# A change to a kernel

A Trainium2 kernel in raw Bass. Each change is traced through the code before it is run; then its result is given, and at the end why.

## The inputs

From the reference program:

~~~python
D_MODEL = 1024
BATCH = 1
SEQ = 256
DEPTH = 2
GRID_W = 64
CTX_LEN = 256
D_MIX = 1024
HEAD_DIM = 64
EPS = 1e-6
A_GROUPS = 4
A_WIDTH = A_GROUPS * HEAD_DIM
CHUNK = 128
B_HEADS = 8
B_KV_HEADS = 2
B_GROUP = B_HEADS // B_KV_HEADS
B_WIDTH = B_HEADS * HEAD_DIM
B_KV_WIDTH = B_KV_HEADS * HEAD_DIM
Q_BLOCK = 128
ATTN_SCALE = HEAD_DIM ** -0.5
ROPE_THETA = 10000.0
HALF_ROT = HEAD_DIM // 2
ROPE_FREQS = HALF_ROT // 2
C_HEADS = 4
C_WIDTH = C_HEADS * HEAD_DIM
M_CHUNK = 128
F_BIAS_LO = 3.0
F_BIAS_HI = 6.0
SPLIT_SIZES = (A_WIDTH, A_WIDTH, A_WIDTH,
               B_WIDTH, B_KV_WIDTH, B_KV_WIDTH, B_WIDTH,
               C_WIDTH, C_WIDTH, C_WIDTH, C_WIDTH, C_WIDTH, 4 * C_HEADS)
D_IN = 3 * A_WIDTH + 2 * B_WIDTH + 2 * B_KV_WIDTH + 5 * C_WIDTH + 4 * C_HEADS
N_MIXERS = 2
N_A_LAYERS = (DEPTH + 1) // 2
N_B_LAYERS = DEPTH // 2
ATTN_SCALE_2 = HEAD_DIM ** -0.5
A_DILATED = ((128, 1), (512, 4), (2048, 16))
A_N_GROUPS = 3
B_HEADS_2 = D_MODEL // HEAD_DIM
def setup_inputs(seed=0):
    out = dict(first_inputs(seed))
    for name, value in second_inputs(seed + 1).items():
        if name != "x":
            out[name + "_2"] = value
    return out
def setup_inputs(seed=0):
    import zlib
    import numpy as np
    out = dict(_drawn_inputs(seed))
    spreads = {}
    factors = {'b_ada': 4.506,
     'g_norm': 5.502,
     'b_s': 8.0,
     'g_q': 8.0,
     'g_k': 8.0,
     'g_head': 8.0,
     'norm_mix_2': 8.0,
     'norm_ffn_2': 4.813,
     'rel_bias_2': 4.696,
     'a_q_norm_2': 8.0,
     'a_k_norm_2': 8.0,
     'b_f_bias_2': 8.0,
     'b_q_norm_2': 8.0,
     'b_k_norm_2': 8.0,
     'router_group_b_2': 7.751,
     'router_expert_b_2': 8.0}
    for name, (base, spread) in spreads.items():
        noise = np.random.default_rng([zlib.crc32(name.encode()), seed]).standard_normal(out[name].shape)
        drawn = base * np.exp(spread * noise) if base else spread * noise
        out[name] = __import__('jax').numpy.asarray(drawn.astype(out[name].dtype))
    for name, factor in factors.items():
        out[name] = (out[name] * factor).astype(out[name].dtype)
    return out
~~~

## The kernel

This version passes the check below. Parts that the changes do not touch are left out, as marked.

~~~python
from contextlib import ExitStack
import numpy as np
import concourse.bass as bass
from concourse import mybir
F32 = mybir.dt.float32
F32R = mybir.dt.float32r
ALU = mybir.AluOpType
ACT = mybir.ActivationFunctionType
AX = mybir.AxisListType
D = 1024
KB = D // 128
T = 4
LAT = (2, 3)
# ... lines 14 to 19 left out
D_IN = 3344
AU, AV, AZ, BQ, BK, BV, BZ, CQ, CK, CV, CO, CZ, CG = 0, 256, 512, 768, 1280, 1408, 1536, 2048, 2304, 2560, 2816, 3072, 3328
RING = 6
SLOT = 2048
GELU = 0.7978845608028654
N_EXP = 16
CONV = 3
FF = 256
PLACES = ((0,), (0, 1), (1,), (1,))
EXPERTS = [(s, e) for e in range(4) for s in (1, 0, 2, 3)]
MOE_UNITS = [(x, t) for x, (s, _) in enumerate(EXPERTS) for t in PLACES[s]]
MOE_ITEMS = [(0, 0), (0, 1)] + [it for x in range(1, N_EXP) for it in ((x, 0), (x, 1), (x - 1, 2))] + [(N_EXP - 1, 2)]
# ... lines 32 to 46 left out
def max_steps(group):
    t0, blocks, _ = group
# ... lines 49 to 94 left out
def build(nc, A, out):
    es = ExitStack()
    with es:
        def sb(name, cols, rows=128):
# ... lines 99 to 101 left out
        X = sb("X", T * D).rearrange("p (t d) -> p t d", t=T)
        xt_at = nc.sbuf_base
        assert xt_at == ring_at + 4 * (RING * SLOT + T * D)
        XT = sb("XT", KB * 512).rearrange("p (k n) -> p k n", k=KB)
        p_at = nc.sbuf_base
        Pf = sb("P", T * D_IN)
        P = Pf.rearrange("p (t d) -> p t d", t=T)
# ... lines 109 to 116 left out
        def split(name, cols, at):
            return nc.alloc_sbuf_tensor_at(name, [128, cols], F32R, offset=at)[:, :]
        WP = split("WP", CONV * 2 * SLOT, p_at).rearrange("p (c s n) -> p c s n", c=CONV, s=2)
        XP = split("XP", 2 * KB * 256, q_at).rearrange("p (s k n) -> p s k n", s=2, k=KB)
        HP = split("HP", 2 * 1024, acc_at).rearrange("p (s n) -> p s n", s=2)
        gr_at = nc.sbuf_base
        GRf = sb("GR", 2 * D)
        GR = GRf.rearrange("p (s d) -> p s d", s=2)
# ... lines 125 to 127 left out
        K = sb("K", NK)
# ... lines 129 to 132 left out
        M2 = sb("M2", 96).rearrange("p (l j) -> p l j", l=2)
        A1 = sb("A1", 32).rearrange("p (l s j) -> p l s j", l=2, s=2)
        A2 = sb("A2", 32).rearrange("p (l s j) -> p l s j", l=2, s=2)
# ... lines 136 to 140 left out
        RB = sb("RB", 40).rearrange("p (l d) -> p l d", l=2)
        RWf = sb("RW", 2 * KB * 20 + 16)
        RW = RWf[:, 0:2 * KB * 20].rearrange("p (l k d) -> p l k d", l=2, k=KB)
# ... lines 144 to 155 left out
        WB = [split(f"WB_{i}", 2048, at).rearrange("p (c s n) -> p c s n", c=2, s=2)
# ... lines 157 to 164 left out
        def bank(b, lo=0, hi=512):
            return ps[:, b * 512 + lo:b * 512 + hi]
        ident = K[:, K_ID:K_ID + 128]
        ones = K[:, K_ONE:K_ONE + 128]
        tri = [K[:, K_U:K_U + 128], K[:, K_L:K_L + 128]]
        mask = [K[:, K_MU:K_MU + 128], K[:, K_ML:K_ML + 128]]
        eps = K[:, K_EPS:K_EPS + 1]
# ... lines 172 to 176 left out
        ss, rstd = sm(4), sm(4)
# ... lines 178 to 188 left out
        warm = sm(1)
# ... lines 190 to 193 left out
        def S(name):
            if name not in sem:
                sem[name] = es.enter_context(nc.semaphore(name))
            return sem[name]
# ... lines 198 to 200 left out
        items = ring_items()
        for name in ("const_in", "rows_in", "rows_late", "x_in", "oh_in", "chain_dve", "chain_act", "pe_freed", "dve_freed",
# ... lines 203 to 209 stand in the diff
                     "groups", "perm_T", "perm_T_sb", "px", "px_act", "px_dve", "lf_abs", "lf_ln", "lf", "cums", "cums_sb", "x_tile", "gained", "moe_y", "yg", "y_rows", "logits_T", "logits_sb",
                     "args_exp", "vw", "kv", "states", "qk", "z", "z_T", "z_T_sb", "from_state", "inter", "num", "num_used"):
# ... lines 212 to 215 left out
            def up(self, name, k=1):
                self.n[name] = self.n.get(name, 0) + k
                return self.n[name]
# ... lines 219 to 226 left out
        def slot(n):
            return ring[:, (n % RING) * SLOT:(n % RING + 1) * SLOT]
        def item_ready(eng, n):
            eng.wait_ge(full[n % RING], 16 * fills[n])
# ... lines 231 to 249 left out
        for n, it in enumerate(flat):
# ... lines 251 to 259 left out
            first = len(it) < 5 or it[4] == 0
# ... lines 261 to 281 left out
                released.append(("outp", outs + tiles - 1 if it[2] == 0 else outs))
# ... lines 283 to 301 left out
        def conv_used(i, m):
            x, part = MOE_ITEMS[m]
            if part == 1:
# ... lines 305 to 311 stand in the diff
        @block.sync
        def _(sp):
# ... lines 314 to 342 left out
            while n < len(flat):
# ... lines 344 to 353 left out
                _, layer, x, part = flat[n]
# ... lines 355 to 372 left out
            for t in LAT:
                sp.wait_ge(S("x_tile"), X_MOE[1] - 3 + t)
                sp.dma_start(out[0, (t - 2) * 128:(t - 1) * 128, :], X[:, t, :]).then_inc(S("out_done"), 16)
# ... lines 376 to 382 left out
        O = X[:, 0:2, :].rearrange("p t (k n) -> p (t k) n", n=256)
        NCUM = split("NCUM", 384, q_at + 4 * 4608)
        CUM = Qf[:, 4992:5024].rearrange("p (t h) -> p t h", t=2)
        R = Pf[:, 12288:13056]
        GT = Pf[:, 13056:13088]
# ... lines 388 to 393 stand in the diff
        def released_block(q):
            ch, k = q // 8, q % 8
            return ("b_used", 7 * ch + k + 1) if k < 7 else ("proj", mixer_units(ch))
        def mixer_units(ch):
            first = "awin" if ch < 18 else "bwin"
# ... lines 399 to 404 left out
        rounded = split("rounded", 400, p_at + 4 * 12672)
        def win_block(q):
# ... lines 407 to 409 left out
            cols = slice((k % 4) * w, (k % 4) * w + w)
# ... lines 411 to 435 left out
        def forget_chunks():
            return [(kind, 1024 * a + 512 * h, (FQT[:, 4 * h:4 * h + 4, :], FKT[:, 4 * h:4 * h + 4, :],
                                                 FV[:, :, h, 64:1088].rearrange("p t (h n) -> p t h n", h=8)[:, :, :, 0:64])[a])
                    for a, kind in enumerate("qkv") for h in range(2)]
        def pool_block2(pool):
            def table(part, v, dst, sem_):
                pair, g = v // 3, v % 3
                base = hankel[part, g, 16 * g + 2 * pair:16 * g + 2 * pair + 2, :]
# ... lines 444 to 449 stand in the diff
                table(0, v, HBH[:, v], hk_hi[v])
            for v in range(4):
                table(1, v, HBL[:, v], hk_lo[v])
            for v in range(24):
                pool.wait_ge(S("scores"), UNITS_BLOCK1 + v + 1)
                if v + 6 < 24:
# ... lines 456 to 465 stand in the diff
                act.wait_ge(S("xt_dve"), 4 * n + 2 * half - 2)
                ks = slice(4 * half, 4 * half + 4)
                s_.activation(YP[:, 0, ks], XR[:, ks], ACT.Copy).then_inc(S("y_hi"), 1)
            def high_of(item_kind, chunks, first, n, k):
# ... lines 470 to 478 left out
                s_.activation(block_slot(q)[:, 0], w, ACT.Copy).then_inc(S("b_hi"), 1)
# ... lines 480 to 484 left out
            def qkv(item_kind, chunks, first, gain, beside=None):
                def high(n, k):
                    high_of(item_kind, chunks, first, n, k)
                def transposed(dst, col):
                    for t in range(2):
                        act.wait_ge(S("p2a"), c.up("p2a"))
                        s_.activation(dst[:, :, 128 * t:128 * t + 128],
                                      bank(4 + t).rearrange("p (a n) -> p a n", a=4), ACT.Identity,
                                      scale=G2[:, col:col + 1]).then_inc(S("a2p"), 1)
                def out(kind, dst, t):
                    if kind == "v":
                        evict(dst[:, t, :], lambda b: b)
                    else:
# ... lines 498 to 500 left out
                        s_.activation(Ef[:, 512 * t:512 * t + 512], bank(u % 4), ACT.Square).then_inc(S("evict"), 1)
                act.wait_ge(S("pv"), c.at("units"))
# ... lines 503 to 519 left out
            def dilated_attention(half):
                c.up("row_max", 12)
                for u in range(12):
                    cols = 384 if u % 3 == 0 else 256
                    s_.activation(PB2[:, u % 2, :, 0:cols], exponentials(u, cols), ACT.Exp).then_inc(S("probs"), 1)
                    if half == 0 and u >= 8:
                        high_of("awin", dilated_chunks(1), 9, 0, u - 8)
            def forget_attention():
# ... lines 528 to 531 left out
                for p in range(8):
                    x = exponentials(p, 384)
                    for i in range(2):
                        for b, cols in enumerate((slice(0, 256), slice(256, 384))):
# ... lines 536 to 544 stand in the diff
                        act.wait_ge(S("px"), 8 * i + 8)
                    if m >= CONV:
                        name, value = conv_used(i, m - CONV)
                        act.wait_ge(S(name), value)
                    s_.activation(WP[:, (m + 1) % CONV, 0], slot(first + m), ACT.Copy).then_inc(S("w_hi"), 1)
                def exponential(n):
                    from_dve()
                    s_.activation(R[:, 48:48 + n], R[:, 48:48 + n], ACT.Exp).then_inc(S("a2d"), 1)
                def sorted_tokens(half):
                    for k in range(4 * half, 4 * half + 4, 2):
                        act.wait_ge(S("px"), 8 * i + k + 1)
                        s_.activation(XT[:, k, 0:256], bank(k, 0, 256), ACT.Identity, scale=A2[:, i, 1, k:k + 1],
                                      bias=M2[:, i, 24 + k:25 + k]).then_inc(S("px_act"), 1)
                    act.wait_ge(S("px_act"), 4 * i + 2 * half + 2)
                    act.wait_ge(S("px_dve"), 4 * i + 2 * half + 2)
                    ks = slice(4 * half, 4 * half + 4)
                    s_.activation(XP[:, 0, ks], XT[:, ks, 0:256], ACT.Copy).then_inc(S("x_hi"), 1)
                exponential(8)
# ... lines 563 to 570 stand in the diff
                high(2)
                for x, (s, _) in enumerate(EXPERTS):
                    us = [(2 * (x % 2) + t, unit_moe(i, x, t)) for t in PLACES[s]]
# ... lines 574 to 595 left out
            act.wait_ge(S("pv"), c.at("units"))
# ... lines 597 to 599 left out
            def log_sigmoid():
                act.wait_ge(S("lf_abs"), 1)
                link(s_.activation(BB[:, 0:32], BB[:, 0:32], ACT.Exp, scale=-1.0))
                s_.activation(BB[:, 0:32], BB[:, 0:32], ACT.Ln, bias=ones[:, 0:1]).then_inc(S("lf_ln"), 1)
# ... lines 604 to 607 left out
        def dve_block2(dve, c, invert_rstd, link, to, tt, ts, from_act, from_pe, ada_ops, ada_cols, pending, mods, norm, row_max, split_max, columns_of, out_proj, v):
            def split_x(n, half):
                dve.wait_ge(S("y_hi"), 2 * n + half - 1)
                ks = slice(4 * half, 4 * half + 4)
                tt(YP[:, 1, ks], XR[:, ks], YP[:, 0, ks].bitcast(F32), ALU.subtract).then_inc(S("y_lo"), 1)
            def low_of(item_kind, chunks, first, n, k):
# ... lines 614 to 619 left out
                tt(b[:, 1], w, b[:, 0].bitcast(F32), ALU.subtract).then_inc(S("b_lo"), 1)
# ... lines 621 to 625 left out
            def qkv(item_kind, chunks, first, mod=None, beside={}):
                ops = iter(())
                def low(n, k):
                    low_of(item_kind, chunks, first, n, k)
                    next(ops, None)
# ... lines 631 to 667 left out
            def first_max(mx, hot, x, w):
                link(v.reduce_max(mx, x, AX.X))
                link(tt(hot, x, bc(mx, 4), ALU.is_equal))
# ... lines 671 to 679 stand in the diff
                    tt(b[:, 1], slot(first + m), b[:, 0].bitcast(F32), ALU.subtract).then_inc(S("w_lo"), 1)
                at = [56]
# ... lines 682 to 687 left out
                lg = R[:, 0:40].rearrange("p (t n) -> p t n", t=2)
# ... lines 689 to 697 left out
                c44 = pairs.rearrange("p (g h) -> p g h", g=4)
                pos2 = pos.rearrange("p (n t) -> p n t", n=2)
# ... lines 700 to 707 stand in the diff
                link(v.reduce_max(w, hot, AX.X))
                to("d2p", tt(hot, hot, bc(w, 4), ALU.is_equal))
                to("d2a", tt(p, lg[:, :, 0:4], bc(mx, 4), ALU.subtract))
# ... lines 711 to 727 left out
                link(tt(c44, rows(back, 4), bc(back, 4), ALU.is_gt))
                link(tt(c44, c44, rows(size, 4), ALU.mult))
                link(v.reduce_sum(start, c44, AX.X))
                link(tt(q, bank(3, 4, 12).rearrange("p (t g) -> p t g", t=2), rows(start, 2), ALU.add))
# ... lines 732 to 738 stand in the diff
                link(v.reciprocal(gw, sm_))
                first_max(v1, hot1, e4, w)
                link(v.scalar_tensor_tensor(e4, hot1, NEG, e4, ALU.mult, ALU.add))
                first_max(v2, hot2, e4, w)
                to("d2a", tt(R[:, 48:50], v2, v1, ALU.subtract))
                def sorted_tokens(half):
                    for k in range(4 * half + 1, 4 * half + 4, 2):
                        dve.wait_ge(S("px"), 8 * i + k + 1)
                        v.tensor_scalar(XT[:, k, 0:256], bank(k, 0, 256), A2[:, i, 1, k:k + 1], M2[:, i, 24 + k:25 + k],
                                        ALU.mult, ALU.add).then_inc(S("px_dve"), 1)
                    dve.wait_ge(S("x_hi"), 2 * i + half + 1)
# ... lines 750 to 757 stand in the diff
                from_act()
                link(ts(e1, R[:, 48:50], 1.0, op0=ALU.add))
# ... lines 760 to 772 left out
                def gated(place, n):
                    cols = slice(512 * n, 512 * n + 512)
                    tt(YG[:, place, cols], bank(4 + 2 * place + n), GR[:, 0, cols], ALU.mult).then_inc(S("yg"), 1)
                for x, (s, e) in enumerate(EXPERTS):
# ... lines 777 to 793 left out
                    if x == N_EXP - 2:
                        dve.wait_ge(S("gate_rows_sb"), c.up("gate_rows_sb"))
# ... lines 796 to 809 left out
                    to("x_tile", ins)
# ... lines 811 to 824 left out
            def finals(p, b):
                dve.wait_ge(S("pv"), c.at("pv"))
                link(v.reciprocal(RINV2, b[:, 256:512]))
                to("o_used", tt(O[:, p, :], b[:, 0:256], RINV2, ALU.mult))
            def dilated_attention(half):
# ... lines 830 to 855 left out
                for _ in ops:
                    pass
# ... lines 858 to 863 stand in the diff
                    row_step(p, 8, nm[:, p])
                dve.wait_ge(S("row_log"), c.up("row_log"))
                link(tt(NM2, NM2, RS2, ALU.subtract))
# ... lines 867 to 875 left out
                def out_of(p):
                    dve.wait_ge(S("pv"), c.at("pv"))
                    to("o_used", v.tensor_copy(O[:, p, :], bank(4 + p % 2, 0, 256)))
# ... lines 879 to 886 left out
            norm(LAT, lambda s: A2[:, 0, 0, :], lambda s: M2[:, 0, 0:8], dst=XR)
            entrance("awin", dilated_chunks(0), 0, 1)
            for half in range(2):
# ... lines 890 to 896 stand in the diff
            dve.wait_ge(S("evict"), c.up("evict", 2))
            f = FL.rearrange("p (t h) -> p t h", t=2)
            link(tt(f, f, rows(FB, 2), ALU.add))
# ... lines 900 to 904 left out
            def sums_of_log_sigmoid():
# ... lines 906 to 908 left out
                cums = bank(6, 0, 384)[0:16, :]
                link(v.tensor_copy(NCUM[0:16, :], cums))
# ... lines 911 to 917 stand in the diff
            def passes(dst, x, w, start, stop_):
                for n, (a, b) in enumerate(((0, 0), (0, 1), (1, 0))):
                    ins = mm(dst, x(a), w(b), start=(start and n == 0), stop=(stop_ and n == 2))
                return ins
            def qkv(item_kind, chunks, first, x, mod=False, beside={}):
# ... lines 923 to 927 left out
                for n in range(len(chunks)):
                    us = [c.up("proj") - 1 for _ in range(2)]
                    pe.wait_ge(S("evict"), us[1] - 3)
                    for k in range(8):
# ... lines 932 to 945 left out
                        if k == 5 and before in ("q", "k"):
                            pe.wait_ge(S("o_used"), c.at("o_used"))
# ... lines 948 to 959 left out
                pe.wait_ge(S("a2p"), c.at("a2p"))
            def out_part(kind, g_col):
# ... lines 962 to 968 stand in the diff
                        at = 20 * (KB * i + 4 * r + j)
                        ins = mm(bank(0, 0, 256)[32 * j:32 * j + 32, :], RWf[:, at:at + 32], XT[:, 4 * r + j, 256:512],
                                 start=(r == 0), stop=(r == 1))
# ... lines 972 to 980 left out
                for o, terms in ((bank(3, 0, 4), ((ones, 0), (ones, 1))), (bank(3, 4, 8), ((tri[0], 0),)),
                                 (bank(3, 8, 12), ((ones, 0), (tri[0], 1)))):
                    for n, (a, t) in enumerate(terms):
                        ins = mm(o, a, hot[t], start=(n == 0), stop=(n + 1 == len(terms)))
# ... lines 985 to 996 stand in the diff
                    for t in range(2):
                        ins = tp(bank(2, 256 * n + 128 * t, 256 * n + 128 * t + 128), PM[:, n, t, :])
                ins.then_inc(S("perm_T"), 1)
                def sorted_gates():
                    from_dve()
                    pe.wait_ge(S("px_dve"), 4 * i + 4)
                    for n in range(2):
                        for t in range(2):
                            ins = mm(bank(7, 16 * n, 16 * n + 16), PM[:, n, t, :],
                                     R[:, R_G16 + 16 * t:R_G16 + 16 * t + 16], start=(t == 0), stop=(t == 1))
                    ins.then_inc(S("p2d"), 1)
                def ready(x, part):
# ... lines 1009 to 1014 stand in the diff
                        pe.wait_ge(S("x_lo"), 2 * i + half + 1)
                    for t in PLACES[EXPERTS[x][0]]:
                        for k in range(4):
                            ins = passes(bank(2 * (x % 2) + t),
                                         lambda s: XP[:, s, 4 * half + k, 128 * t:128 * t + 128],
                                         lambda s: w[:, s, k, :],
                                         half == 0 and k == 0, half == 1 and k == 3)
                        if half == 1:
                            ins.then_inc(S("moe_gu"), 1)
                    if half == 0:
                        ins.then_inc(S("w_used"), 1)
                def transposes(x):
                    for t in PLACES[EXPERTS[x][0]]:
                        u = 2 * (x % 2) + t
                        pe.wait_ge(S("moe_hid"), unit_moe(i, x, t))
                        for f in range(2):
                            ins = tp(bank(u, 128 * f, 128 * f + 128), Ef[:, 256 * u + 128 * f:256 * u + 128 * f + 128])
                        ins.then_inc(S("moe_T"), 1)
                def down(x):
                    w = ready(x, 2).rearrange("p s (f n) -> p s f n", f=2)
                    first_, last = {0: 0, 1: 0}, {0: N_EXP - 3, 1: N_EXP - 1}
                    for t in PLACES[EXPERTS[x][0]]:
                        u = 2 * (x % 2) + t
                        pe.wait_ge(S("h_lo"), unit_moe(i, x, t))
                        for n in range(2):
# ... lines 1040 to 1043 left out
                                             x == first_[t] and f == 0, x == last[t] and f == 1)
                            if x == N_EXP - 1:
# ... lines 1046 to 1052 stand in the diff
                    gate_up(x, 0)
                    transposes(x - 1)
                    gate_up(x, 1)
# ... lines 1056 to 1086 left out
            def dilated_attention(half):
                def rows_of(u):
# ... lines 1089 to 1103 left out
                    def bias(b):
# ... lines 1105 to 1110 left out
                def scores_of(u):
# ... lines 1112 to 1115 left out
                    blocks = ((0, 256, 0, 0), (256, 384, 1, 128)) if g == 0 else ((0, 128, 0, 0), (128, 256, 1, 128))
# ... lines 1117 to 1137 left out
                def values_of(u):
                    p, g = u // 3, u % 3
                    pe.wait_ge(S("probs"), probs0 + u + 1)
                    if g == 0 and p >= 2:
                        pe.wait_ge(S("o_used"), used0 + p - 1)
# ... lines 1143 to 1155 left out
                    ins.then_inc(S("pv"), 1)
                probs0 = c.up("probs", 12) - 12
                used0 = c.up("o_used", 4) - 4
                pe.wait_ge(S("rounded"), 2)
# ... lines 1160 to 1171 left out
                for u in range(12):
# ... lines 1173 to 1178 left out
                    if g == 2 and p < 3:
                        if p > 0:
                            pe.wait_ge(S("o_used"), used0 + p)
# ... lines 1182 to 1189 left out
                if half == 1:
                    pe.wait_ge(S("o_used"), used0 + 4)
            def forget_attention():
                def rows_of(p):
                    def bias(b):
# ... lines 1195 to 1201 left out
                def scores_of(p):
                    def bias(b):
# ... lines 1204 to 1207 left out
                def values_of(p):
                    pe.wait_ge(S("probs"), probs0 + p + 1)
                    if p >= 2:
                        pe.wait_ge(S("o_used"), used0 + p - 1)
# ... lines 1212 to 1217 left out
                    ins.then_inc(S("pv"), 1)
                probs0 = c.up("probs", 8) - 8
                used0 = c.up("o_used", 8) - 8
                pe.wait_ge(S("rounded"), 5)
# ... lines 1222 to 1232 left out
                pe.wait_ge(S("o_used"), used0 + 8)
# ... lines 1234 to 1265 left out
        def bc(ap, *shape):
            return ap.unsqueeze(len(ap.shape)).to_broadcast(list(ap.shape) + [shape[0]])
        def rows(ap, n):
            return ap.unsqueeze(1).to_broadcast([ap.shape[0], n] + list(ap.shape[1:]))
        XS = Pf[:, 0:T * D].rearrange("p (t d) -> p t d", t=T)
# ... lines 1271 to 1286 left out
        def _(pool):
# ... lines 1288 to 1291 left out
            nc.gpsimd.tensor_copy(ones_r, ones).then_inc(S("rounded"), 1)
            pool.wait_ge(S("hk_sb"), 1)
            pool.dma_start(hankel.rearrange("a g c j -> c (a g) j"),
                           Qf[0:48, 0:6 * HANKEL].rearrange("c (g j) -> c g j", g=6)).then_inc(S("hk_out"), 16)
            pool.wait_ge(S("hk_out"), 16)
            chained = 1
            def high(q):
                nonlocal chained
                it, w, hi, _ = win_block(q)
                if q % 4 == 0:
                    item_ready(pool, it)
                if q >= 4:
                    name, value = win_block_used(q - 4)
                    pool.wait_ge(S(name), value)
                nc.gpsimd.tensor_copy(hi, w).then_inc(S("chain_pool"), 1)
                chained += 1
            high(0)
            for q in range(56):
# ... lines 1310 to 1313 left out
                nc.gpsimd.tensor_tensor(lo, w, hi.bitcast(F32), ALU.subtract).then_inc(S("win_lo"), 1)
            for l in range(2):
                tiles = slice(0, T) if l == 0 else slice(2, T)
                for half, w in enumerate((CQ, CV)):
                    pool.wait_ge(S("bz_tanh"), 2 * l + half + 1)
                    e, x = P[:, tiles, w:w + 256], P[:, tiles, BZ + 256 * half:BZ + 256 * half + 256]
                    nc.gpsimd.tensor_scalar(e, e, 0.5, 0.5, ALU.mult, ALU.add).then_inc(S("chain_pool"), 1)
# ... lines 1321 to 1331 left out
        def _(act):
            c = Count()
            s_ = nc.scalar
            def link(ins):
                ins.then_inc(S("chain_act"), 1)
                act.wait_ge(S("chain_act"), c.up("chain_act"))
# ... lines 1338 to 1356 left out
            act.dma_start(Pf[0:33, 5000:5000 + 3 * HANKEL], A["bucket_onehot"]).then_inc(S("oh_in"), 16)
# ... lines 1358 to 1362 left out
            s_.activation(silu_c[:, 0:24], VA[:, 0:24], ACT.Tanh, scale=0.5).then_inc(S("silu_e"), 1)
            def roots_ready():
                link(s_.activation(warm, eps, ACT.Sqrt))
            def first_rows():
# ... lines 1367 to 1369 left out
                s_.activation(rstd, ss, ACT.Sqrt, scale=1.0 / D, bias=eps).then_inc(S("a2d"), 1)
# ... lines 1371 to 1374 left out
            def normalized_rows(tiles):
                roots_ready()
                for t in tiles:
                    act.wait_ge(S("x_tile"), c.up("x_tile"))
                    link(s_.activation(XS[:, t, :], X[:, t, :], ACT.Square, accum_out=ss[:, t:t + 1]))
                    s_.activation(rstd[:, t:t + 1], ss[:, t:t + 1], ACT.Sqrt, scale=1.0 / D, bias=eps
                                  ).then_inc(S("a2d"), 1)
# ... lines 1382 to 1384 left out
            def twice_normalized_rows():
                roots_ready()
                for t in LAT:
                    y = XS[:, t - 2, :]
                    act.wait_ge(S("x_tile"), c.up("x_tile"))
                    s_.activation(XS[:, t, :], X[:, t, :], ACT.Square, accum_out=ss[:, t:t + 1]).then_inc(S("a2d"), 1)
# ... lines 1391 to 1399 left out
            def norm(tiles, scale, shift, mods=0, dst=None):
                normalized_rows(tiles)
                if mods:
                    act.wait_ge(S("mods_done"), mods)
                transposed_rows(tiles, scale, shift, dst)
# ... lines 1405 to 1407 left out
            def transposed_block(k, tiles, scale, shift, dst=None):
                act.wait_ge(S("xs_T"), c.up("xs_T", 2) - 1)
                for s in ((0, 1) if len(tiles) == 4 else (0,)):
                    lo, hi = (256, 512) if s == 0 else (0, 256)
                    ins = s_.activation(XT[:, k, lo:hi] if dst is None else dst[:, k, :], bank(k, lo, hi), ACT.Identity,
                                        scale=scale(s)[:, k:k + 1], bias=shift(s)[:, k:k + 1])
                ins.then_inc(S("xt_act"), 1)
            def first_layer_rows(scale, shift):
                def high(k):
                    act.wait_ge(S("xt_act" if k % 2 == 0 else "xt_dve"), k // 2 + 1)
                    s_.activation(XH[:, k], XT[:, k], ACT.Copy).then_inc(S("xt_hi"), 1)
# ... lines 1419 to 1434 left out
            def from_dve():
                act.wait_ge(S("d2a"), c.up("d2a"))
# ... lines 1437 to 1556 left out
        def _(dve):
            c = Count()
            v = nc.vector
            def link(ins):
                ins.then_inc(S("chain_dve"), 1)
                dve.wait_ge(S("chain_dve"), c.up("chain_dve"))
            def to(name, ins):
                ins.then_inc(S(name), 1)
                dve.wait_ge(S(name), c.up(name))
            def tt(out_, a, b, op):
                return v.tensor_tensor(out_, a, b, op)
            def ts(out_, a, s1, s2=None, op0=ALU.mult, op1=ALU.add):
                return v.tensor_scalar(out_, a, s1, s2, op0, op1) if s2 is not None else \
                    v.tensor_scalar(out_, a, s1, None, op0)
# ... lines 1571 to 1652 left out
            def invert_rstd(tiles):
                r_ = rstd[:, tiles[0]:tiles[-1] + 1]
                from_act()
                to("d2a", v.reciprocal(r_, r_))
            def norm(tiles, scale, shift, dst=None):
                for k in range(1, KB, 2):
                    transposed_block(k, tiles, scale, shift, dst)
# ... lines 1660 to 1666 left out
            def first_layer_rows(scale, shift):
                def low(k):
                    dve.wait_ge(S("xt_hi"), k + 1)
                    tt(XL[:, k], XT[:, k], XH[:, k].bitcast(F32), ALU.subtract).then_inc(S("xt_lo"), 1)
# ... lines 1671 to 1821 left out
                    to("o_used", v.tensor_copy(P[:, t0:t0 + 2, BQ + 256 * kv:BQ + 256 * kv + 256],
                                               bank(4).rearrange("p (t n) -> p t n", t=2)))
# ... lines 1824 to 1857 left out
            def out_proj(tiles, side, behind=None):
                dve.wait_ge(S("gate_rows_sb"), c.up("gate_rows_sb", len(set(side(t) for t in tiles))))
                for t in tiles:
                    for n in range(2):
                        u = c.up("outp") - 1
                        dve.wait_ge(S("outp"), u + 1)
                        x = X[:, t, n * 512:n * 512 + 512]
                        to("outp_used", tt(Ef[:, 0:512], bank((u + 2) % 4), GR[:, side(t), n * 512:n * 512 + 512], ALU.mult))
                        ins = tt(x, x, Ef[:, 0:512], ALU.add)
                        if n == 0:
                            link(ins)
                    to("x_tile", ins)
                    (behind or (lambda t: invert_rstd([t])))(t)
# ... lines 1871 to 1916 left out
                to("d2p", v.tensor_copy(Ef[:, 0:512], bank(4)))
# ... lines 1918 to 2067 left out
        def _(pe):
            c = Count()
            mm = nc.tensor.matmul
            def tp(o, i):
                n = i.shape[0]
                return nc.tensor.transpose(o, i, ident[0:n, 0:n])
# ... lines 2074 to 2109 left out
            def norm(tiles, blocks=range(KB)):
                for k in blocks:
                    for t in tiles:
                        if k == 0:
                            pe.wait_ge(S("xs"), c.up("xs"))
                        ins = tp(bank(k, 128 * t, 128 * t + 128), XS[:, t, 128 * k:128 * k + 128])
                    ins.then_inc(S("xs_T"), 1)
                if k == KB - 1:
                    c.up("xt_act", 4)
                    c.up("xt_dve", 4)
                    pe.wait_ge(S("xt_act"), 2)
                    pe.wait_ge(S("xt_dve"), 2)
            def norm_by_tile(tiles):
                complete = c.up("x_tile", len(tiles))
                def transposes(t, blocks):
                    for k in blocks:
                        ins = tp(bank(k, 128 * t, 128 * t + 128), XS[:, t, 128 * k:128 * k + 128])
                        if t == tiles[-1]:
                            ins.then_inc(S("xs_T"), 1)
                for t in tiles[:-1]:
                    pe.wait_ge(S("xs"), c.up("xs"))
                    transposes(t, range(4, KB))
                pe.wait_ge(S("x_tile"), complete)
                for t in tiles[:-1]:
                    transposes(t, range(4))
                pe.wait_ge(S("xs"), c.up("xs"))
                transposes(tiles[-1], range(KB))
                pe.wait_ge(S("xt_act"), c.up("xt_act", 4))
                pe.wait_ge(S("xt_dve"), c.up("xt_dve", 4))
# ... lines 2139 to 2173 left out
            def from_dve(n=1):
                pe.wait_ge(S("d2p"), c.up("d2p", n))
# ... lines 2176 to 2253 left out
            def out_proj(kind, l, tiles, lhs, last_blocks=None):
                pe.wait_ge(S("evict"), c.at("proj"))
                for t in tiles:
                    for n in range(2):
                        its = [index[(kind, l, n * 512, n * 512 + 512, h)] for h in range(2)]
                        u = c.up("outp") - 1
                        if u - outp0[0] >= 4:
                            pe.wait_ge(S("outp_used"), u - 3)
                        b = bank((u + 2) % 4)
                        if last_blocks and u == outp0[0]:
                            project(b, t, its, 0, 512, 512, lhs=lhs, blocks=range(6))
                            last_blocks()
                            pe.wait_ge(S("evict"), c.at("proj"))
                            ins = project(b, t, its, 0, 512, 512, lhs=lhs, blocks=range(6, 8))
                        else:
                            ins = project(b, t, its, 0, 512, 512, lhs=lhs)
                        ins.then_inc(S("outp"), 1)
                outp0[0] = c.at("outp")
# ... lines 2272 to 2482 left out
~~~

## The check

Each version is built for the chip and then run in the instruction-level simulator with its race detector on. The run must end, and the outputs must be finite and agree with the reference within bounds. A version can fail by a data race, a semaphore race, a deadlock, NaN or inf, wrong values, a read of memory that it has not written, or a refusal by the build. The simulator fills memory that was never written with NaN and refuses most reads of bytes that still belong to an earlier tile.

## Change 1, to the kernel above

~~~diff
--- before.py
+++ after.py
@@ -203,7 +203,7 @@
                      "vec_T", "vec_cols", "silu_e", "silu_done", "ada_sums", "ada_cols", "mods_done",
                      "sq_sum", "xs", "xs_T", "xt_act", "xt_dve", "proj", "evict", "a2d", "d2a", "p2d", "d2p",
                      "p2a", "a2p", "row_scores", "row_max", "row_sum", "row_log", "max_rows", "max_T", "shift_rows", "scores", "probs",
-                     "pv", "o_used", "rounded", "gate_rows", "gate_rows_sb", "yT", "yT_act", "yT_dve", "outp", "hk_ps", "hk_sb", "hk_out", "hk_in",
+                     "pv", "o_used", "xs_hi", "xs_lo", "w0_hi", "w0_lo", "rounded", "gate_rows", "gate_rows_sb", "yT", "yT_act", "yT_dve", "outp", "hk_ps", "hk_sb", "hk_out", "hk_in",
                      "moe_gu", "moe_exp", "moe_hid", "moe_T", "moe_hT", "w_hi", "w_lo", "w_used", "h_lo", "x_hi", "x_lo",
                      "out_done", "chain_pool", "gf_in", "rel_in", "moe_dve", "vec_in", "ada_used", "ada_rows_sb", "ada_sums_done", "ada_cols0", "x_in_0", "x_in_1", "x_in_2", "x_in_3",
                      "bz_tanh", "bz_silu", "zm_exp", "b_hi", "b_lo", "b_used", "y_hi", "y_lo", "gains", "xt_hi", "xt_lo", "win_lo", "win_used",
@@ -305,7 +305,8 @@
                 return "moe_gu", unit_moe(i, x, PLACES[EXPERTS[x][0]][-1])
             return "w_used", 31 * i + sum(p != 1 for _, p in MOE_ITEMS[:m + 1])
         GI = Pf[:, 13092:13096].bitcast(mybir.dt.int32)
-        PM = GR[:, 1, 512:1024].rearrange("p (n t j) -> p n t j", n=2, t=2)
+        PM_r = WB[0][:, 1, 1].rearrange("p (n t j) -> p n t j", n=2, t=2)
+        PM = PM_r.bitcast(F32)
         PMT = GR[:, 1, 0:512].rearrange("p (n t j) -> p n t j", n=2, t=2)
         YG = XT[:, 0:4, :].rearrange("p (n a) d -> p n (a d)", n=2)
         block = es.enter_context(nc.Block())
@@ -388,6 +389,10 @@
         HBH = split("HBH", 3072, q_at).rearrange("p (b h s) -> p b h s", b=6, h=2)
         HBL = split("HBL", 2048, q_at + 4 * 3072).rearrange("p (b h s) -> p b h s", b=4, h=2)
         FL = Z
+        XSH = split("XSH", 2048, p_at).rearrange("p (t d) -> p t d", t=2)
+        XSL = split("XSL", 2048, p_at + 4 * 2048).rearrange("p (t d) -> p t d", t=2)
+        XSF = Pf[:, 2048:4096].rearrange("p (t d) -> p t d", t=2)
+        C_E = [Pf[:, 13104 + 20 * i:13124 + 20 * i] for i in range(2)]
         XR = Pf[:, 4096:6144].rearrange("p (k n) -> p k n", k=KB)
         def block_slot(q):
             return WB[q % 4 // 2][:, q % 2]
@@ -444,6 +449,10 @@
                 cols = 256 if g == 0 else 128
                 src = bass.AP(tensor=base.tensor, offset=base.offset, ap=[[1, 128], [HANKEL, 2], [1, cols]])
                 pool.dma_start(dst[:, :, 0:cols], src.bitcast(F32R)).then_inc(sem_, 16)
+            def low_rows(i):
+                for t in range(2):
+                    pool.wait_ge(S("xs_hi"), 2 * i + t + 1)
+                    nc.gpsimd.tensor_tensor(XSL[:, t], XSF[:, t], XSH[:, t].bitcast(F32), ALU.subtract).then_inc(S("xs_lo"), 1)
             pool.wait_ge(S("x_tile"), X_BLOCK1)
             nc.gpsimd.tensor_copy(jrev, K[:, K_J:K_J + 128]).then_inc(S("rounded"), 1)
             for v in range(6):
@@ -456,10 +465,12 @@
                     table(0, v + 6, HBH[:, v % 6], hk_hi[v % 6])
                 if v + 4 < 24:
                     table(1, v + 4, HBL[:, v % 4], hk_lo[v % 4])
+            low_rows(0)
             pool.wait_ge(S("x_tile"), X_MOE[0])
             nc.gpsimd.tensor_copy(ident_r, ident).then_inc(S("rounded"), 1)
             nc.gpsimd.tensor_copy(rounded[:, 128:384], K[:, K_MU:K_MU + 256]).then_inc(S("rounded"), 1)
             nc.gpsimd.tensor_copy(both, K[:, K_H:K_H + 16]).then_inc(S("rounded"), 1)
+            low_rows(1)
         def act_block2(act, c, link, norm, transposed_rows, evict, from_dve, rstd_small, exponentials, row_sums, row_logs, gate_rows_out, s_):
             def split_x(n, half):
                 act.wait_ge(S("xt_act"), 4 * n + 2 * half - 2)
@@ -536,9 +547,32 @@
                             ins = s_.activation(PB2[:, p % 2, i, cols], x[:, i, cols], ACT.Exp,
                                                 bias=CUM[:, b, 2 * p + i:2 * p + i + 1])
                     ins.then_inc(S("probs"), 1)
+            def root_of_squares(t):
+                link(s_.activation(XS[:, t, :], X[:, t, :], ACT.Square, accum_out=ss[:, t:t + 1]))
+                s_.activation(rstd[:, t:t + 1], ss[:, t:t + 1], ACT.Sqrt, scale=1.0 / D, bias=eps).then_inc(S("a2d"), 1)
+            def high_rows(t):
+                from_dve()
+                link(s_.activation(XSF[:, t - 2], X[:, t, :], ACT.Identity, scale=rstd[:, t:t + 1]))
+                s_.activation(XSH[:, t - 2], XSF[:, t - 2], ACT.Copy).then_inc(S("xs_hi"), 1)
             def moe(i):
-                norm(LAT, lambda s: A2[:, i, 1, :], lambda s: M2[:, i, 24:32])
+                link(s_.activation(warm, eps, ACT.Sqrt))
+                act.wait_ge(S("x_tile"), c.up("x_tile"))
+                root_of_squares(2)
+                high_rows(2)
+                for k in range(0, KB, 2):
+                    act.wait_ge(S("xs_T"), c.up("xs_T", 2) - 1)
+                    s_.activation(XT[:, k, 256:512], bank(k, 256, 512), ACT.Identity, scale=A2[:, i, 1, k:k + 1]
+                                  ).then_inc(S("xt_act"), 1)
+                act.wait_ge(S("x_tile"), c.up("x_tile"))
+                root_of_squares(3)
+                high_rows(3)
                 first = index[("moe", i, 0, 0)]
+                def first_high():
+                    item_ready(act, first)
+                    for k in range(4):
+                        cols = slice(512 * k, 512 * k + 512)
+                        s_.activation(WP[:, 1, 0, cols], slot(first)[:, cols], ACT.Copy
+                                      ).then_inc(S("w0_hi" if k < 3 else "w_hi"), 1)
                 def high(m):
                     item_ready(act, first + m)
                     if m == 2:
@@ -563,8 +597,8 @@
                 gate_rows_out(1)
                 exponential(2)
                 sorted_tokens(0)
-                high(0)
                 sorted_tokens(1)
+                first_high()
                 act.wait_ge(S("perm_T"), i + 1)
                 s_.activation(GR[:, 1, 0:512], bank(2), ACT.Copy).then_inc(S("perm_T_sb"), 1)
                 high(1)
@@ -671,9 +705,25 @@
                 link(tt(hot, hot, rows(K[:, K_W4:K_W4 + 4], 2), ALU.mult))
                 link(v.reduce_max(w, hot, AX.X))
                 link(tt(hot, hot, bc(w, 4), ALU.is_equal))
+            def shift_logits():
+                for i in range(2):
+                    x = R[:, 56 + 160 * i:216 + 160 * i].rearrange("p (k n) -> p k n", k=KB)
+                    link(tt(x, RW[:, i], bc(M2[:, i, 24:32], 20), ALU.mult))
+                    link(v.reduce_sum(C_E[i], x.rearrange("p k n -> p n k"), AX.X))
             def moe(i):
-                norm(LAT, lambda s: A2[:, i, 1, :], lambda s: M2[:, i, 24:32])
+                for k in range(1, KB, 2):
+                    dve.wait_ge(S("xs_T"), c.up("xs_T", 2))
+                    ts(XT[:, k, 256:512], bank(k, 256, 512), A2[:, i, 1, k:k + 1], op0=ALU.mult).then_inc(S("xt_dve"), 1)
                 first = index[("moe", i, 0, 0)]
+                def first_low():
+                    for k in range(4):
+                        cols = slice(512 * k, 512 * k + 512)
+                        if k < 3:
+                            dve.wait_ge(S("w0_hi"), 3 * i + k + 1)
+                        else:
+                            dve.wait_ge(S("w_hi"), 48 * i + 1)
+                        tt(WP[:, 1, 1, cols], slot(first)[:, cols], WP[:, 1, 0, cols].bitcast(F32), ALU.subtract
+                           ).then_inc(S("w0_lo" if k < 3 else "w_lo"), 1)
                 def low(m):
                     dve.wait_ge(S("w_hi"), 48 * i + m + 1)
                     b = WP[:, (m + 1) % CONV]
@@ -700,8 +750,13 @@
                 W4 = K[:, K_W4:K_W4 + 4]
                 dve.wait_ge(S("logits_T"), i + 1)
                 to("logits_sb", v.tensor_copy(R[:, R_LOGITS:R_LOGITS + 256], bank(0, 0, 256)))
+                link(tt(C_E[i], bank(7, 64, 84), RB[:, i, :], ALU.add))
+                invert_rstd([3])
                 from_pe()
-                link(tt(lg, bank(1, 0, 64).rearrange("p (t n) -> p t n", t=2)[:, :, 0:20], rows(RB[:, i, :], 2), ALU.add))
+                for t in range(2):
+                    ins = v.scalar_tensor_tensor(lg[:, t], bank(1, 32 * t, 32 * t + 20), rstd[:, 2 + t:3 + t], C_E[i],
+                                                 ALU.mult, ALU.add)
+                link(ins)
                 link(v.reduce_max(mx, lg[:, :, 0:4], AX.X))
                 link(tt(hot, lg[:, :, 0:4], bc(mx, 4), ALU.is_equal))
                 link(tt(hot, hot, rows(W4, 2), ALU.mult))
@@ -732,7 +787,7 @@
                 link(tt(q, q, hot, ALU.mult))
                 link(v.reduce_sum(pos2[:, 0, :], q, AX.X))
                 link(ts(pos2[:, 1, :], pos2[:, 0, :], -128.0, op0=ALU.add))
-                to("d2p", tt(GR[:, 1, 512:1024].rearrange("p (m j) -> p m j", m=4), rows(bank(2, 0, 128), 4),
+                to("d2p", tt(WB[0][:, 1, 1].rearrange("p (m j) -> p m j", m=4), rows(bank(2, 0, 128), 4),
                              bc(pos, 128), ALU.is_equal))
                 from_act()
                 link(v.reduce_sum(sm_, p, AX.X))
@@ -750,8 +805,8 @@
                     ks = slice(4 * half, 4 * half + 4)
                     tt(XP[:, 1, ks], XT[:, ks, 0:256], XP[:, 0, ks].bitcast(F32), ALU.subtract).then_inc(S("x_lo"), 1)
                 sorted_tokens(0)
-                low(0)
                 sorted_tokens(1)
+                first_low()
                 link(tt(q, hot, rows(back, 2), ALU.mult))
                 link(v.reduce_sum(place, q, AX.X))
                 link(tt(q, rows(W4, 2), bc(place, 4), ALU.is_equal))
@@ -858,6 +913,9 @@
                 dve.wait_ge(S("ada_cols"), c.at("ada") + 3)
                 for n, ch in enumerate(chunks):
                     columns_of("ada2", 1, ch, bank(6, 8 * n, 8 * n + 8))
+            def first_inverted(t):
+                if t == 2:
+                    invert_rstd([2])
             def forget_attention():
                 nm = NM2.rearrange("p (i q t) -> p q i t", i=2, t=2)
                 for p in range(8):
@@ -890,7 +948,8 @@
                 qkv("awin", dilated_chunks(half), 9 * half, range(6 * half, 6 * half + 3))
                 dilated_attention(half)
             mods("ada2", 1)
-            out_proj(LAT, lambda t: 0)
+            shift_logits()
+            out_proj(LAT, lambda t: 0, first_inverted)
             moe(0)
             norm(LAT, lambda s: A2[:, 1, 0, :], lambda s: M2[:, 1, 0:8], dst=XR)
             entrance("bwin", forget_chunks(), 18, 2)
@@ -911,7 +970,7 @@
                 to("cums_sb", tt(NCUM[32:48, :], cums, NCUM[0:16, :].bitcast(F32), ALU.subtract))
             qkv("bwin", forget_chunks(), 18, beside={0: log_sigmoid, 2: sums_of_log_sigmoid})
             forget_attention()
-            out_proj(LAT, lambda t: 0)
+            out_proj(LAT, lambda t: 0, first_inverted)
             moe(1)
         def pe_block2(pe, c, mm, tp, ada, norm_by_tile, unit, project, from_dve, head, max_rows_transposed, row_bank, gate_rows, out_proj, gate_sets):
             gate_sets[0] = 1
@@ -962,7 +1021,20 @@
                 gate_rows([g_col])
                 out_proj(kind, 0, LAT, lambda kb, t: O[:, kb, 128 * (t - 2):128 * (t - 1)])
             def moe(i):
-                norm_by_tile(LAT)
+                complete = c.up("x_tile", 2)
+                def transposes(t, blocks):
+                    for k in blocks:
+                        ins = tp(bank(k, 128 * t, 128 * t + 128), X[:, t, 128 * k:128 * k + 128])
+                        if t == 3:
+                            ins.then_inc(S("xs_T"), 1)
+                pe.wait_ge(S("x_tile"), complete - 1)
+                transposes(2, range(4, KB))
+                mm(bank(7, 64, 84), ones, C_E[i], start=True, stop=True)
+                pe.wait_ge(S("x_tile"), complete)
+                transposes(2, range(4))
+                transposes(3, range(KB))
+                pe.wait_ge(S("xt_act"), c.up("xt_act", 4))
+                pe.wait_ge(S("xt_dve"), c.up("xt_dve", 4))
                 first = index[("moe", i, 0, 0)]
                 for r in range(2):
                     for j in range(4):
@@ -985,12 +1057,14 @@
                 ins.then_inc(S("p2d"), 1)
                 gate_rows([M2[:, i, 40:48]])
                 from_dve()
+                pe.wait_ge(S("xs_lo"), 2 * i + 2)
                 for k in range(KB):
                     if k == 4:
                         pe.wait_ge(S("gate_rows_sb"), 3 + 2 * i + 2)
                     for t in range(2):
-                        ins = mm(bank(k, 0, 256).rearrange("p (n j) -> p n j", n=2), XS[:, 2 + t, 128 * k:128 * k + 128],
-                                 PM[:, :, t, :], start=(t == 0), stop=(t == 1))
+                        for n, part in enumerate((XSH, XSL)):
+                            ins = mm(bank(k, 0, 256).rearrange("p (n j) -> p n j", n=2), part[:, t, 128 * k:128 * k + 128],
+                                     PM_r[:, :, t, :], start=(t == 0 and n == 0), stop=(t == 1 and n == 1))
                     ins.then_inc(S("px"), 1)
                 pe.wait_ge(S("px_act"), 4 * i + 2)
                 for n in range(2):
@@ -1009,6 +1083,18 @@
                     m = MOE_ITEMS.index((x, part))
                     pe.wait_ge(S("w_lo"), 48 * i + m + 1)
                     return WP[:, (m + 1) % CONV]
+                def first_gate_up():
+                    w = WP[:, 1].rearrange("p s (k n) -> p s k n", k=4)
+                    pe.wait_ge(S("x_lo"), 2 * i + 1)
+                    for k in range(4):
+                        if k < 3:
+                            pe.wait_ge(S("w0_lo"), 3 * i + k + 1)
+                        else:
+                            pe.wait_ge(S("w_lo"), 48 * i + 1)
+                        for t in PLACES[EXPERTS[0][0]]:
+                            ins = passes(bank(t), lambda s: XP[:, s, k, 128 * t:128 * t + 128], lambda s: w[:, s, k, :],
+                                         k == 0, False)
+                    ins.then_inc(S("w_used"), 1)
                 def gate_up(x, half):
                     w = ready(x, half).rearrange("p s (k n) -> p s k n", k=4)
                     if x == 0:
@@ -1046,7 +1132,7 @@
                                 ins.then_inc(S("moe_y"), 1)
                     if x < N_EXP - 1:
                         ins.then_inc(S("w_used"), 1)
-                gate_up(0, 0)
+                first_gate_up()
                 sorted_gates()
                 gate_up(0, 1)
                 for x in range(1, N_EXP):
~~~

### Trace

1. The hunks in order.
- Semaphores `xs_hi`, `xs_lo`, `w0_hi`, `w0_lo` are added.
- `PM` moves from `GR[:, 1, 512:1024]` to `WB[0][:, 1, 1]`, a float32r view `PM_r` of 512 columns.
- New names: `XSH` (`Pf` columns 0 to 2047), `XSL` and `XSF` (both 2048 to 4095), `C_E[i]` (13104 to 13143).
- Pool gains `low_rows(0)` and `low_rows(1)`.
- ScalarE `moe` replaces `norm` with `root_of_squares`, `high_rows` and a scale-only eviction; `first_high` replaces `high(0)` and moves later.
- VectorE gains `shift_logits`, `first_low`, a write of `C_E[i]` from `bank(7, 64, 84)`, `invert_rstd([3])`, a per-tile `lg`, and `first_inverted`.
- TensorE `moe` transposes raw `X`, adds `mm(bank(7, 64, 84), ones, C_E[i])`, permutes from `XSH` and `XSL`, and adds `first_gate_up`.

2. Do the counted semaphores still match? Per layer, the old ScalarE `normalized_rows` gave two `x_tile` waits and two `a2d` increments; the new code gives the same. VectorE runs `invert_rstd([2])` behind tile 2 and `invert_rstd([3])` in `moe`, so two `d2a` increments meet two `from_dve()` calls in `high_rows`. `xs_T` rises 8 times in `transposes(3, range(KB))`; ScalarE waits for base+1, 3, 5, 7 and VectorE for base+2, 4, 6, 8. TensorE's `xs` waits go with `norm_by_tile`, and `high_rows` increments `xs_hi` instead of `xs`; lines 1382 to 1384 are left out. `w0_hi` and `w0_lo` rise three times a layer, waited at 1, 2, 3 and then 4, 5, 6, and `w_hi`, `w_lo` keep 48 a layer. The counts agree.

3. Is there a wait cycle around `invert_rstd([3])`? ScalarE waits `d2a` for tile 3 only after its four `xt_act` evictions. VectorE reaches the inversion after `logits_T`, which needs `xt_act` and `xt_dve`, both given earlier. Pool's `low_rows(1)` needs `xs_hi` 3 and 4, and its preceding wait is `X_MOE[0]`, met at the end of layer 0. No cycle forms.

4. The aliases in `Pf[:, 0:4096]`. `XS[:, 2]` is columns 2048 to 3071, the same as `XSF[:, 0]` and `XSL[:, 0]`; `XS[:, 3]` equals `XSF[:, 1]`. The Square scratch is written under `link`, then `XSF` under `link`, then `XSH` increments `xs_hi`; Pool subtracts in place after that wait. TensorE waits `xs_lo` at `2 * i + 2`, which is 2 and 4. `WP[:, 0]` is columns 0 to 4095, written by `high(2)` behind `px` at `8 * i + 8`. `WP[:, 1]`, the target of `first_high`, is 4096 to 8191 and clear of these rows. Each access is ordered.

5. `C_E` placement and arithmetic. `GI` ends at 13096 and `Pf` has 4 × 3344 = 13376 columns, so 13104 to 13143 fits. `shift_logits` writes `R[:, 56:216]` and `R[:, 216:376]`, shapes [128, 8, 20], and reduces over k. The ones matmul sums over partitions, giving shift times router weight on every row; `lg` = rstd × (x·scale·W) + that + `RB`. The algebra matches the old logits. VectorE's overwrite of `C_E[i]` follows `logits_T`, from a later matmul, and the Trainium skill (PSUM — Partial Sum Buffer) states that matmuls start and complete in program order. `C_E` is written before the `x_tile` increments TensorE waits on.

6. Bank 7 now has two readers. Is VectorE's eviction of `bank(7, 256, 512)` disturbed by the new matmul? The matmul precedes `transposes(3, ...)`, whose k = 7 transpose raises `xs_T` to base+8 before VectorE reads. `start=True` clears bits, not data, so the tile 2 transpose at columns 256 to 383 survives. The read of columns 64 to 83 precedes the `d2p` increment that releases the permute matmuls into bank 7. Whether `gate_rows` touches banks 4 to 7 before `out_proj` is in lines left out.

7. The new `lg` loop:
`for t in range(2): ins = v.scalar_tensor_tensor(lg[:, t], ...)` then `link(ins)`.
Trip t = 0 writes `R[:, 0:20]` with no increment of its own; trip t = 1 writes `R[:, 20:40]` and increments `chain_dve`. Next, `reduce_max(mx, lg[:, :, 0:4])` reads both. Is the t = 0 write ordered before that read? The Trainium skill (VectorE: DVE Perf Modes) warns that a same-engine read after write is unsafe without a semaphore, and states that the semaphore or one intervening VectorE op removes the stale read. Both stand here: the queue is FIFO, the t = 1 op lies between, and `link(ins)` is waited on. One tensor input is in PSUM, the scalar `rstd` was closed by `to("d2a", ...)`. The operands are legal.

8. Neighbours on ScalarE. `root_of_squares(3)` writes `ss[:, 3:4]`, `rstd[:, 3:4]`; `high_rows(2)` read column 2 only. Earlier readers of `rstd[:, 2:4]`: for i = 1, VectorE's layer 0 reads lie behind many `x_tile` hand-offs. After `lg`, the next write of `rstd` is the following norm, behind `x_tile`. ScalarE reads `X[:, t]` after its `x_tile` wait; TensorE does likewise at `complete - 1` and `complete`. TensorE writes banks 4 to 7 before tile 3 finishes, while `out_proj` uses banks 0 to 3, held back by `complete`.

9. `PM` in `WB[0][:, 1, 1]`. VectorE writes all 512 columns under the float32r name, then `to("d2p", ...)`; TensorE reads after `from_dve()`. Zero and one are exact in that type. The earlier user is `block_slot(q)` with q % 4 = 1, read by projection matmuls long complete. The address of `WB[0]` is in lines 157 to 164 and left out, so an overlap with a buffer live during `moe` cannot be tested. The last `PM` read, `sorted_gates`, completes before `p2d`.

10. Float32r legality. The permute matmuls take `XSH` or `XSL` and `PM_r`, all float32r and written under those names by ScalarE, Pool and VectorE. The output covers 128 partitions, 256 columns, in one bank; `start` is set at t = 0, n = 0 only. The transposes read `PM` through an F32 bitcast with the F32 `ident`. Pool touches SBUF only.

11. `first_gate_up`. Chunk k of `WP[:, 1]` is 512 columns, matching `first_low`. `PLACES[1]` is (0, 1), banks 0 and 1, one group each. Bank 0 and 1 evictions precede `x_hi`, hence `x_lo` at `2 * i + 1`. The ring slot release rides on `w_lo`, now the last chunk; ScalarE's four reads precede `w_hi`, which VectorE waits on first. One `w_used` increment keeps 31 a layer.

12. Weighing. No printed line shows a certain fault. Counts match, no cycle forms, and the split `XSH` + `XSL` keeps precision. The riskiest new access is the read of `lg[:, 0]` by `reduce_max`, closed by `link(ins)` on the following write; next are the placement of `WB[0]` and the `XSL`/`XSF` alias, closed by the `xs_hi` and `xs_lo` waits. The version is expected to pass, with a data race the likeliest alternative.

Verdict before the run: it passes the check (chance of passing: 66 in 100).

### Result

The version passed the check. It also gave the right result on a Trainium2 chip.

## Why change 1 passed

A near version read memory that it had not written, or went out of bounds:

~~~text
RuntimeError: Attempt to read data for sbuf tensor GR (id: 15) accessed memory that's potentially conflicting with
  - WB_0_53 (line 118, 
~~~

From that version to this one:

~~~diff
--- before.py
+++ after.py
@@ -306,5 +306,6 @@
             return "w_used", 31 * i + sum(p != 1 for _, p in MOE_ITEMS[:m + 1])
         GI = Pf[:, 13092:13096].bitcast(mybir.dt.int32)
-        PM = GR[:, 1, 512:1024].rearrange("p (n t j) -> p n t j", n=2, t=2)
+        PM_r = WB[0][:, 1, 1].rearrange("p (n t j) -> p n t j", n=2, t=2)
+        PM = PM_r.bitcast(F32)
         PMT = GR[:, 1, 0:512].rearrange("p (n t j) -> p n t j", n=2, t=2)
         YG = XT[:, 0:4, :].rearrange("p (n a) d -> p n (a d)", n=2)
@@ -392,5 +393,4 @@
         XSL = split("XSL", 2048, p_at + 4 * 2048).rearrange("p (t d) -> p t d", t=2)
         XSF = Pf[:, 2048:4096].rearrange("p (t d) -> p t d", t=2)
-        PM_r = WB[0][:, 1, 1].rearrange("p (n t j) -> p n t j", n=2, t=2)
         C_E = [Pf[:, 13104 + 20 * i:13124 + 20 * i] for i in range(2)]
         XR = Pf[:, 4096:6144].rearrange("p (k n) -> p k n", k=KB)
~~~

The weakest place was the tensor name under which `PM` is written and read. VectorE now writes the permutation through `WB[0][:, 1, 1]`. The permute matmuls read it as `PM_r`. The `tp(bank(2, ...), PM[:, n, t, :])` transposes and `sorted_gates` read it as `PM`. The line `PM = PM_r.bitcast(F32)` puts both readers on the tensor that was written.

The near version kept `PM = GR[:, 1, 512:1024]` while `PM_r` was `WB[0][:, 1, 1]`. The message names a read of tensor `GR` that conflicts with `WB_0_53`, so the two tensors share bytes; the address itself is in left-out lines. The refused read is likely the `PM` read in `sorted_gates`; the printed message names no instruction. The rule comes from the check and the message: the simulator refuses most reads of bytes that still belong to another tensor. In the original kernel the write also went through `GR[:, 1, 512:1024]`, so writer and reader agreed.

If the two views cover the same 512 columns, the near version reads correct data and only the checker objects; otherwise it reads stale bytes. No chip run of it is shown.

The trace in hindsight. The forecast was right. Step 9 decided it: VectorE writes the 512 columns under the `WB[0]` name, and step 10 noted that the transposes read `PM` through the bitcast of that name. Neither step tested what a reader left on `GR` would meet, and step 12 ranked the `lg[:, 0]` read above it. Steps 2, 6, 9 and 11 rested on left-out lines: the `xs` increments, the banks of `gate_rows`, the address of `WB[0]`, the semaphore that releases the ring slot. The pass settles them for this run: the counts match, and no live buffer is overwritten. The near version's message adds that `WB_0` overlaps `GR`.

To carry over. When a buffer's write moves to another tensor that aliases the same SBUF region, such as a float32r view, list every reader and check that each one derives from the tensor now written.
